# A change to a kernel

A Trainium2 kernel in Tile. Each change is traced through the code before it is run; then its result is given, and at the end why.

## The inputs

From the reference program:

~~~python
D_MODEL = 1024
BATCH = 1
SEQ = 1024
DEPTH = 1
EPS = 1e-6
POOL_WINDOWS = (2, 4, 8, 16)
N_POOL_GROUPS = len(POOL_WINDOWS)
POOL_WIDTH = D_MODEL // 2
POOL_GC = POOL_WIDTH // N_POOL_GROUPS
HEAD_DIM = 64
N_Q_HEADS = (D_MODEL // 2) // HEAD_DIM
N_KV_HEADS = 2
GROUP = N_Q_HEADS // N_KV_HEADS
ATTN_WIDTH = N_Q_HEADS * HEAD_DIM
KV_WIDTH = N_KV_HEADS * HEAD_DIM
WINDOW = 128
BLOCK = 128
NEG_INF = -1e30
ROPE_THETA = 500000.0
ROT_DIM = HEAD_DIM // 4
N_BRANCHES = 2
GATE_WIDTH = N_BRANCHES * D_MODEL
IN_SPLITS = (POOL_WIDTH, POOL_WIDTH + ATTN_WIDTH, POOL_WIDTH + ATTN_WIDTH + KV_WIDTH,
             POOL_WIDTH + ATTN_WIDTH + 2 * KV_WIDTH)
IN_WIDTH = POOL_WIDTH + ATTN_WIDTH + 2 * KV_WIDTH + GATE_WIDTH
D_FF = 4 * D_MODEL
kernel_name = "hybrid_pool_swa_sink_gated_block"
_drawn_inputs = setup_inputs
def setup_inputs(seed: int = 0) -> dict:
    key = jax.random.key(seed)
    ks = jax.random.split(key, 16)
    nrm = jax.random.normal
    f32 = jnp.float32
    def gain(k):
        return 1.0 + 0.1 * nrm(k, (DEPTH, D_MODEL), f32)
    return {
        "x": nrm(ks[0], (BATCH, SEQ, D_MODEL), f32),
        "g_mix_pre": gain(ks[1]),
        "w_in": nrm(ks[2], (DEPTH, D_MODEL, IN_WIDTH), f32) * D_MODEL ** -0.5,
        "b_in": 0.02 * nrm(ks[3], (DEPTH, IN_WIDTH), f32),
        "w_pool": nrm(ks[4], (DEPTH, N_POOL_GROUPS, POOL_GC, POOL_GC), f32) * POOL_GC ** -0.5,
        "pool_scale": 1.0 + 0.1 * nrm(ks[5], (DEPTH, POOL_WIDTH), f32),
        "attn_sinks": 0.5 * nrm(ks[6], (DEPTH, N_Q_HEADS), f32),
        "w_branch_pool": nrm(ks[7], (DEPTH, POOL_WIDTH, D_MODEL), f32) * POOL_WIDTH ** -0.5,
        "w_branch_attn": nrm(ks[8], (DEPTH, ATTN_WIDTH, D_MODEL), f32) * ATTN_WIDTH ** -0.5,
        "w_out": nrm(ks[9], (DEPTH, D_MODEL, D_MODEL), f32) * D_MODEL ** -0.5,
        "g_mix_post": gain(ks[10]),
        "g_mlp_pre": gain(ks[11]),
        "w_up": nrm(ks[12], (DEPTH, D_MODEL, D_FF), f32) * D_MODEL ** -0.5,
        "w_down": nrm(ks[13], (DEPTH, D_FF, D_MODEL), f32) * D_FF ** -0.5,
        "g_mlp_post": gain(ks[14]),
    }
def setup_inputs(seed=0):
    import zlib
    import numpy as np
    out = dict(_drawn_inputs(seed))
    spreads = {}
    factors = {'b_in': 3.3, 'attn_sinks': 8.0}
    for name, (base, spread) in spreads.items():
        noise = np.random.default_rng([zlib.crc32(name.encode()), seed]).standard_normal(out[name].shape)
        drawn = base * np.exp(spread * noise) if base else spread * noise
        out[name] = __import__('jax').numpy.asarray(drawn.astype(out[name].dtype))
    for name, factor in factors.items():
        out[name] = (out[name] * factor).astype(out[name].dtype)
    return out
~~~

## The kernel

This version passes the check below. Parts that the changes do not touch are left out, as marked.

~~~python
import numpy as np
from contextlib import ExitStack, nullcontext
import concourse.bass as bass
import concourse.tile as tile
from concourse import mybir
from concourse._compat import with_exitstack
F32 = mybir.dt.float32
F32R = mybir.dt.float32r
AF = mybir.ActivationFunctionType
ALU = mybir.AluOpType
AX = mybir.AxisListType
P = 128
S = 1024
D = 1024
NT = S // P
NK = D // P
# ... lines 17 to 19 left out
NH = 8
HD = 64
ROT = 16
THETA = 500000.0
F = 4096
NF = F // P
HEAD_ORDER = (0, 4, 1, 5, 2, 6, 3, 7)
# ... lines 27 to 44 stand in the diff
    cp = ctx.enter_context(tc.tile_pool(name="cp", bufs=1))
    bcp = ctx.enter_context(tc.tile_pool(name="bcp", bufs=2))
    st = ctx.enter_context(tc.tile_pool(name="st", bufs=3))
    wp = ctx.enter_context(tc.tile_pool(name="wp", bufs=6))
    sp = ctx.enter_context(tc.tile_pool(name="sp", bufs=3))
    psa_pool = tc.tile_pool(name="psa", bufs=1, space=bass.MemoryType.PSUM)
    psum = {"pool": psa_pool.__enter__(), "bufs": {"sc": 2, "mm": 4}}
    z_dram, y_dram, u_dram, s_dram = (spill[i:j] for i, j in ((0, 16), (16, 20), (20, 24), (24, 28)))
    cnt = [0]
    def nm(s):
        cnt[0] += 1
        return f"{s}_{cnt[0]}"
    def stage(shape):
        return st.tile([P] + shape, F32, tag="st", name=nm("st"))
    def wslot(shape):
        return wp.tile([P] + shape, F32R, tag="wh", name=nm("wh"))
    yp_pool = tc.tile_pool(name="yy", bufs=4, side="right")
    yy = yp_pool.__enter__()
    ga_ = ctx.enter_context(tc.tile_pool(name="ga", bufs=6))
    ap_pool = tc.tile_pool(name="ap", bufs=1)
    ap_ = ap_pool.__enter__()
    def at(tag, bufs, shape, dt=F32):
        return ap_.tile([P] + shape, dt, tag=tag, name=nm(tag), bufs=bufs)
    def bank(tag, shape=None):
        return psum["pool"].tile([P] + (shape or [512]), F32, tag=tag, name=nm(tag), bufs=psum["bufs"][tag])
    def small(n=8, tag="sm"):
        return sp.tile([P, n], F32, tag=tag, name=nm(tag))
    def flat(t):
        return t.rearrange("p a b -> p (a b)")
    def f32(ap):
        return ap.bitcast(F32)
    def split(hi, lo, src, eng=dve, first=None):
        if first is None:
            act.copy(hi, src)
        else:
            first.tensor_copy(hi, src)
        return eng.tensor_tensor(lo, src, f32(hi), ALU.subtract)
    def rsqrt(out_r, sums, n):
        s = small()
        act.activation(s[:, :n], sums, AF.Sqrt, scale=1.0 / D, bias=eps)
        ms = small()
        dve.tensor_scalar(ms[:, :n], sums, 1.0 / D, EPS, ALU.mult, ALU.add)
        r = small()
        dve.reciprocal(r[:, :n], s[:, :n])
        t = small()
        if n == 1:
            dve.scalar_tensor_tensor(t[:, :1], r[:, :1], r[:, :1], ms[:, :1], ALU.mult, ALU.mult)
        else:
            dve.tensor_tensor(t[:, :n], r[:, :n], r[:, :n], ALU.mult)
            dve.tensor_tensor(t[:, :n], t[:, :n], ms[:, :n], ALU.mult)
        dve.tensor_scalar(t[:, :n], t[:, :n], -0.5, 1.5, ALU.mult, ALU.add)
        dve.tensor_tensor(out_r, r[:, :n], t[:, :n], ALU.mult)
# ... lines 97 to 116 left out
    cst = cp.tile([P, C_N], F32, name="cst")
    vec = cp.tile([P, V_N], F32, name="vec")
    snk = cp.tile([P, NH], F32, name="snk")
    nsnk = cp.tile([P, NH], F32, name="nsnk")
    r1 = cp.tile([P, NT], F32, name="r1")
    eps = cp.tile([P, 1], F32, name="eps")
    zeros = nc.const_aps.tensor(0.0, [P, 512], F32).bitcast(F32R)
    ws_first = stage([768])
    nc.scalar.dma_start(ws_first[:, :512], w_qkv[0][:, :512])
    dve.memset(eps, EPS)
    pad = sp.tile([P, 32], F32, name="pad", bufs=1)
    dve.memset(pad, NEG)
    warm = small(1, "warm")
    act.activation(warm, eps, AF.Identity)
    ident = cst[:, C_ID:C_ID + P]
    from_prev = cst[:, C_MASK:C_MASK + P].bitcast(mybir.dt.uint32)
    own_t = cst[:, C_MASK + P:C_MASK + 2 * P]
    neg = pad[:, :1]
    def bcast(src, n):
        t = bcp.tile([P, 1024], F32, tag="bc", name=nm("bc"))
        nc.sync.dma_start(t[:, :n], src.unsqueeze(0).broadcast_to([P, n]))
        return t
    xpool = tc.tile_pool(name="xp", bufs=16, side="right", reuse_waits="tile")
# ... lines 140 to 223 stand in the diff
        a, b = pre[h] = stage([2, 2, 256]), stage([2, 2, 256])
        for t, c in ((a, 0), (b, 2)):
            for i in range(2):
                nc.sync.dma_start(t[:, i].rearrange("p m (k n) -> p m k n", n=P),
                                  w_ba[4 * h + i:4 * h + i + 3:2, :, c:c + 2, :].rearrange("m p k n -> p m k n"))
    def presum(h):
        (a11, a21), (a12, a22) = ([flat(t[:, i]) for i in range(2)] for t in pre[h])
# ... lines 231 to 239 left out
    def presum_store(h):
        a, b = pre.pop(h)
        for j, t in enumerate((b[:, 1], a[:, 0], b[:, 0], a[:, 1])):
            nc.sync.dma_start(s_dram[2 * h:2 * h + 2, :, 256 * j:256 * j + 256].rearrange("m p c -> p m c"), t)
    presum_load(0)
    khi = at("khi", 1, [S], F32R)
# ... lines 246 to 298 stand in the diff
    def wide(ap):
        return ap.unsqueeze(1).unsqueeze(1).broadcast_to([P, 2, 2, P])
    def score_all(n):
        for g in range(2):
            score(n, g)
    def score(n, g):
        qt = qts[n]
        k0 = max(n - 1, 0) * P
        nk = 2 * P if n else P
        if g == 0:
            scores[n] = at("s8", 3, [2, 4, P])
        s4 = scores[n][:, :, 2 * g:2 * g + 2, :]
        sb = bank("sc", [2, 2, 256])
        for i in range(2):
            m = 2 * g + i
            for j, (qx, kx) in enumerate(((0, klo), (1, khi), (0, khi))):
                for kv in range(2):
                    r = slice(kv * HD, (kv + 1) * HD)
                    pe.matmul(sb[:, kv, i, :nk], qt[r, qx, m * P:(m + 1) * P], kx[r, k0:k0 + nk],
                              start=j == 0, stop=j == 2)
        act.copy(s4, sb[:, :, :, nk - P:nk])
        prev[n, g] = s4, sb[:, :, :, :P] if n else wide(neg)
    prev, soft = {}, {}
    def score_prev(n, g):
        s4, other = prev.pop((n, g))
        dve.copy_predicated(s4, wide(from_prev), other)
    def softmax_max(n):
        s8 = scores[n].rearrange("p a b k -> p (a b) k")
# ... lines 327 to 331 left out
    def softmax_exp(n, heads):
        s8, nmx, es, den = soft[n]
# ... lines 334 to 337 left out
    def softmax_scale(n):
        s8, nmx, es, den = soft.pop(n)
# ... lines 340 to 343 left out
    def attend_t(n):
        s8 = scores.pop(n)
        pt = [at("s4", 4, [NH, P], F32R) for _ in range(2)]
        bs = bank("sc", [2, 4, P])
        for kv in range(2):
# ... lines 349 to 352 left out
    def attend_own(n):
        if n:
            pt = probs[n][0]
            pc = [at("s4", 4, [NH, P], F32R) for _ in range(2)]
            for t, s in zip(pc, pt):
                dve.tensor_tensor(t, f32(s), own_t.unsqueeze(1).broadcast_to([P, NH, P]), ALU.mult)
            probs[n] = pt, pc
    WINDOW = ((HD, 0), (3 * HD, 4 * HD))
    def attend_v(n):
        pt, pc = probs.pop(n)
        yt = yy.tile([P, 2, 512], F32, tag="y", name=nm("yt"))
        vp = ((vs[n - 1], pt), (dvs[n], pc)) if n else ((vs[0], pt),)
        yb = bank("sc", [2, 512])
        mms = [(kv, v, p, ph) for v, p in vp for ph in range(2) for kv in range(2)]
        for j, (kv, v, p, ph) in enumerate(mms):
            c = WINDOW[kv][ph]
            pe.matmul(yb[:, kv], v[:, c:c + P], p[ph][:, 4 * kv:4 * kv + 4].rearrange("p i q -> p (i q)"),
                      start=j < 2, stop=j >= len(mms) - 2)
        act.copy(flat(yt), flat(yb))
        for kv in range(2):
            attend_store(nc.sync, n, yt, kv, kv)
        halves[n] = yt
    halves = {}
    def attend_store(q, n, yt, kv, h, **how):
        q.dma_start(y_dram[:, kv * HD:(kv + 1) * HD, n * P:(n + 1) * P].rearrange("m p q -> p m q"),
                    yt[h * HD:(h + 1) * HD, kv, :].rearrange("p (m q) -> p m q", q=P), **how)
    def attend_sum(n):
# ... lines 380 to 390 stand in the diff
        hi, lo = wslot(shape), wslot(shape)
        split(hi, lo, ws)
        return hi, lo
    def mm_fm(bs, whi, wlo, rhs, nk):
        for k in range(nk):
            for th in range(2):
                for hl in range(2):
                    pe.matmul(bs[th], whi[:, k, :], rhs(k, hl, th), start=k == 0 and hl == 0, stop=False)
            for th in range(2):
                pe.matmul(bs[th], wlo[:, k, :], rhs(k, 0, th), start=False, stop=k == nk - 1)
    def xr(k, hl, th):
        return xs_[k][th][:, hl, :]
    OPERAND = {1: "B11", 2: "B21", 3: "B22", 4: "T4", 5: "T1", 6: "T2", 7: "T3"}
    class Pairs:
        def __init__(self, src, big, result, close_first, close0, close1, close_third):
            self.src, self.big, self.result = src, big, result
# ... lines 407 to 411 left out
        def load(self, f, t=None):
            t = stage([NK, P]) if t is None else t
            nc.sync.dma_start(t, self.src[f])
            self.raw[f] = t
        def operand(self, p, i):
            r0, r1_ = self.raw[2 * p], self.raw.get(2 * p + 1)
            if i in (5, 6, 3):
                if p not in self.sums:
                    self.sums[p] = ga_.tile([P, 2, 4, P], F32, tag="ga", name=nm("ws"))
                    dve.tensor_tensor(self.sums[p][:, 0], r1_[:, :4], r1_[:, 4:], ALU.add)
                src, s2 = self.sums[p][:, 0], self.sums[p][:, 1]
                if i == 6:
                    dve.tensor_tensor(s2, src, r0[:, :4], ALU.subtract)
                    src = s2
                elif i == 3:
                    src = r0[:, 4:]
                    dve.tensor_tensor(src, src, s2, ALU.subtract)
            elif i == 7:
                src = r0[:, :4]
                dve.tensor_tensor(src, r0[:, :4], r1_[:, :4], ALU.subtract)
            else:
                src = r0[:, :4] if i == 1 else r0[:, 4:] if i == 2 else r1_[:, 4:]
# ... lines 434 to 436 left out
        def both(self, p, i, j, src, tile_):
            hi, lo = tile_([2, 4, P]), tile_([2, 4, P])
# ... lines 439 to 442 left out
            t = self.sums[p] = ga_.tile([P, 2, 4, P], F32, tag="ga", name=nm("ws"))
# ... lines 444 to 457 left out
        def mm(self, b, p, i, kts=range(4), after=False):
# ... lines 459 to 472 left out
        def start(self, p, b, src=None):
# ... lines 474 to 534 left out
    def ar(shape):
        return ga_.tile([P] + shape, F32R, tag="ga", name=nm("ar"))
    def half(p, i):
        if i == 1:
            gt.f0[p] = ga_.tile([P, S], F32, tag="ga", name=nm("f0"))
# ... lines 540 to 549 left out
        act.copy(f[:, 512:] if i == 1 else f[:, :512], b)
        if i == 2:
            nc.sync.dma_start(f_spill(p), gt.f0.pop(p))
    def load_wb(gi):
        ws = stage([D])
        nc.sync.dma_start(ws, w_bp[gi])
        sc = vec[:, V_PS + gi:V_PS + gi + 1]
        def high():
            wb[gi] = wslot([D]), wslot([D])
            act.activation(wb[gi][0], ws, AF.Identity, scale=sc)
        def low():
            dve.scalar_tensor_tensor(wb[gi][1], ws, sc, f32(wb[gi][0]), ALU.mult, ALU.subtract)
        (lazy if gi > 1 else between[0]).extend((high, low))
    def wb_mm(gi):
        whi, wlo = wb[gi]
        t = ga_.tile([P, D], F32, tag="ga", name=nm("wt"))
        bs = [bank("mm") for _ in range(2)]
        for dj, b in enumerate(bs):
            if dj:
                yield 3 * 0.227
            for j, (ph, w) in enumerate(((0, whi), (1, whi), (0, wlo))):
                pe.matmul(b, wpts[0][:, ph, gi, :], w[:, dj * 512:(dj + 1) * 512], start=j == 0, stop=j == 2)
        for dj, b in enumerate(bs):
            act.copy(t[:, dj * 512:(dj + 1) * 512], b)
        nc.sync.dma_start(wbp_dram[:, :, gi, :].rearrange("m c n -> c m n"), t.rearrange("c (m n) -> c m n", n=P))
        yield 3 * 0.227
    wpts = []
    spilled = (8, 9, 0, 1, 2, 3, 4, 5)
# ... lines 578 to 603 stand in the diff
            if j == 0:
                between[0].append(lambda: gt.operand(*steps[1]))
                between[0].append(lambda: gt.operand(*steps[2]))
            between[0].append(lambda j=j: gt.operand(*steps[j + 3]))
            if i == 1:
                gt.load(2 * steps[j + 4][0])
# ... lines 610 to 612 left out
            yield from half(p, i)
            if j % 4 == 3:
                flush(lazy)
                yield from wb_mm(gi)
    stream = others()
    owed = [0.0]
    def fill(t):
        owed[0] += t
        while owed[0] > 0:
            c = next(stream, None)
            if c is None:
                owed[0] = 0.0
                return
            owed[0] -= c
    chains = {}
    def chain_start(gi):
        f = chains[gi][0]
        act.activation(f, f, AF.Identity, bias=vec[:, V_BU + gi:V_BU + gi + 1])
        chains[gi] = f, 1
    def chain_steps(gis):
        for gi in gis:
            f, step = chains[gi]
            w = WINDOWS[gi]
            if gi % 2 == 0:
                t = g32([S])
# ... lines 638 to 644 stand in the diff
            dve.tensor_copy(t[:, :step], f[:, :step])
            if step == 1:
                chain_u.append((gi, f))
            chains[gi] = t, 2 * step
    chain_u = []
    def chain_neg():
        if chain_u:
            gi, f = chain_u.pop(0)
            act.activation(f, f, AF.Identity, scale=-1.0 * WINDOWS[gi])
            nc.scalar.dma_start(u_dram[gi], f)
    pool_raw = {}
    def pool_diff(gi):
        w, (t, step) = WINDOWS[gi], chains.pop(gi)
        dve.scalar_tensor_tensor(t[:, :w - 1], t[:, :w - 1], 1.0 * w, cst[:, C_CNT:C_CNT + w - 1], ALU.mult, ALU.mult)
        nc.gpsimd.dma_start(t, u_dram[gi], accum_op=ALU.add)
        pool_raw[gi] = t
    def pool_split(gi, tile_):
        hi, lo = ysp[gi] = [flat(tile_([2, 512])) for _ in range(2)]
        t, r = pool_raw.pop(gi), 1.0 / WINDOWS[gi]
        act.activation(hi, t, AF.Identity, scale=r)
        dve.scalar_tensor_tensor(lo, t, r, f32(hi), ALU.mult, ALU.subtract)
    def gate_first(f, b):
        act.copy(f, b)
    def gate_close(m, f):
        gate_finish(m, f)
    def gate_finish(m, f):
        dve.tensor_tensor(f, f, rb, ALU.mult)
# ... lines 672 to 676 left out
        act.activation(f, f, AF.Sigmoid, bias=vec[:, V_BG + m:V_BG + m + 1])
# ... lines 678 to 682 left out
    def gate_result():
        return flat(yy.tile([P, 2, 512], F32, tag="y", name=nm("z")))
# ... lines 685 to 687 left out
    def load_x(kt, place):
        for k in (kt, 4 + kt):
            t = place()
            nc.sync.dma_start(t, xt[k])
            raw_x.setdefault(kt, []).append(t)
    def scale_gate(kt):
        a = raw_x[kt][0]
        act.activation(a, a, AF.Identity, scale=vec[:, V_G + kt:V_G + kt + 1])
    def sum_gate(kt):
        gb = vec[:, V_G + 4 + kt:V_G + 5 + kt]
        a0, a1, b0, b1 = (t[:, th * 512:(th + 1) * 512] for t in raw_x[kt] for th in range(2))
# ... lines 699 to 702 left out
    def split_gate(kt, place):
        for names, src in zip((("T1", "T3"), ("T4", "T2")), raw_x.pop(kt)):
            hi, lo = place(), place()
            split(flat(hi), flat(lo), src)
            for i, n in enumerate(names):
                gt.X[n][kt] = hi[:, i, :], lo[:, i, :]
    for kt in range(4):
        for n, (k, th) in (("B11", (kt, 0)), ("B21", (4 + kt, 0)), ("B22", (4 + kt, 1))):
# ... lines 711 to 744 stand in the diff
        softmax_exp(0, range(3, 8))
        score_prev(1, 0)
# ... lines 747 to 753 stand in the diff
        wpts.append(wpt)
        fill(3.7)
        for n in range(NT):
            attend_t(n)
            attend_own(n)
            if n == 0:
                presum(1)
            flush(due[0])
            if n + 1 < NT:
                early = 1.0 if n > 2 else 0.0
                softmax_exp(n + 1, range(4))
                fill(early)
                softmax_exp(n + 1, range(4, 8))
# ... lines 767 to 772 stand in the diff
                hurry[0] = False
            else:
                fill(4.0)
                split_gate(0, lambda: xp.tile([P, 2, 512], F32R, tag="x", name=nm("T")))
            if n == 6:
                scale_gate(0)
# ... lines 779 to 784 left out
            hurry[0] = n < NT - 3
            fill(1.2 if n < NT - 1 else 0.0)
            hurry[0] = False
            if n + 2 < NT:
                score_all(n + 2)
                if n == 0:
                    presum(1)
                score_prev(n + 2, 0)
                score_prev(n + 2, 1)
            if n == 2:
# ... lines 795 to 804 stand in the diff
            if n + 2 < NT:
                softmax_max(n + 2)
            if n:
                attend_sum(n - 1)
        gt.sums56(8)
        gt.sums37(8)
        fill(1e3)
# ... lines 812 to 816 left out
        attend_sum(NT - 1)
    ap_pool.__exit__(None, None, None)
    psa_pool.__exit__(None, None, None)
    psum["pool"] = ctx.enter_context(tc.tile_pool(name="ps", bufs=4, space=bass.MemoryType.PSUM,
                                                reuse_waits="tile"))
    psum["bufs"] = {"at": 4, "mm": 4}
    gp_pool = tc.tile_pool(name="gp", bufs=17, reuse_waits="tile")
# ... lines 824 to 828 left out
    def g_place():
        return g32([S])
    def load_f0(p):
        f = gt.f0[p] = ga_.tile([P, S], F32, tag="ga", name=nm("f0")) if 1 <= p <= 7 else g32([S])
# ... lines 833 to 835 left out
    def xp_tile(shape):
        return xp.tile([P] + shape, F32R, tag="x", name=nm("wx"))
# ... lines 838 to 840 left out
    with tc.manual_schedule(engines={mybir.EngineType.PE, mybir.EngineType.DVE, mybir.EngineType.Activation,
                                     mybir.EngineType.SP}):
        load_x(1, g_place)
        load_x(2, g_place)
        gt.m1(6, bank("mm"), ga_.tile([P, S], F32, tag="ga", name=nm("f0")))
        gt.split37(8, wslot)
        gt.split56(8, wslot)
        gt.m1(7, bank("mm"), ga_.tile([P, S], F32, tag="ga", name=nm("f0")))
# ... lines 849 to 859 left out
        held = g32([2, 512])
# ... lines 861 to 912 left out
    def attn_lo(name, o):
        hi, lo = attn[name]
# ... lines 915 to 922 left out
        act.activation(flat(t), flat(t), AF.Identity, scale=-1.0)
# ... lines 924 to 928 left out
    def yp_tile(shape):
        return xp.tile([P] + shape, F32R, tag="x", name=nm("yp"))
# ... lines 931 to 936 left out
    with tc.manual_schedule(engines=MANUAL):
# ... lines 938 to 942 left out
        gt.mm(gt.chain[0], 0, 6, after=True)
# ... lines 944 to 949 left out
        gt.mm(gt.chain[0], 0, 7, after=True)
# ... lines 951 to 1024 left out
        hi = wslot([NK, P])
        act.copy(flat(hi), flat(ba_sums[p]))
        ba_sums[p] = ba_sums[p], hi
    def ba_sums_lo(p):
        q, hi = ba_sums.pop(p)
        lo = wslot([NK, P])
        dve.tensor_tensor(flat(lo), flat(q), flat(f32(hi)), ALU.subtract)
        ba_put(p, (5, 6, 3, 7), hi, lo)
    def ba_mm(b, p, i, after=False):
# ... lines 1034 to 1044 left out
        ba_mm(b, p, 2, after=True)
        dve.tensor_tensor(z[:, U], z[:, U], b, ALU.mult)
    def ba_m6(p):
        ba_f[p] = ga_.tile([P, S], F32, tag="ga", name=nm("fv"))
# ... lines 1049 to 1061 left out
        ba_mm(b, p, 4, after=True)
# ... lines 1063 to 1065 left out
        ba_mm(b, p, 3, after=True)
        dve.tensor_tensor(f, f, b, ALU.add)
        dve.tensor_tensor(z[:, V], z[:, V], f, ALU.mult)
    with tc.manual_schedule(engines=MANUAL):
# ... lines 1070 to 1080 left out
        gt.mm(c, 6, 4, after=True)
# ... lines 1082 to 1084 left out
        gt.mm(e, 6, 3, after=True)
# ... lines 1086 to 1100 left out
        gt.mm(b7, 7, 4, after=True)
# ... lines 1102 to 1108 left out
        gt.mm(b5, 7, 3, after=True)
# ... lines 1110 to 1161 left out
        act.activation(dst, src, AF.Identity, scale=-1.0)
# ... lines 1163 to 1166 left out
    def merged(m):
        zp = zm[m]
        first, second = zp[:, :512], zp[:, 512:]
        if m < 4:
            if m % 2 == 0:
                s3raw.append(ga_.tile([P, 2, 512], F32, tag="ga", name=nm("s3")))
# ... lines 1173 to 1180 left out
    def sum4(k):
        first = zm[4 + k][:, :512]
# ... lines 1183 to 1185 left out
    def wo_split(name, c, src, tile_):
        hi, lo = tile_(name + "h"), tile_(name + "l")
# ... lines 1188 to 1199 left out
    def wo_early(name):
        return yy.tile([P, D], F32R, tag="y", name=nm(name))
    def wraw(shape):
        return wp.tile([P] + shape, F32, tag="wh", name=nm("qr"))
# ... lines 1204 to 1214 left out
        for th in range(2):
# ... lines 1216 to 1220 left out
    with tc.manual_schedule(engines=MANUAL):
# ... lines 1222 to 1251 left out
    xqpool = tc.tile_pool(name="xq", bufs=4, side="right", reuse_waits="tile")
    xq = xqpool.__enter__()
    opool = tc.tile_pool(name="wo", bufs=12, side="right", reuse_waits="tile")
# ... lines 1255 to 1258 left out
    junk_b = bcp.tile([P, D], F32, tag="bc", name="junk_b")
# ... lines 1260 to 1273 left out
    def wo_mm(bs, a, w, after=False):
# ... lines 1275 to 1330 left out
        tmp = ga_.tile([P, 2, 512], F32, tag="ga", name=nm("tt"))
# ... lines 1332 to 1334 left out
        act.activation(t3, b12, AF.Identity, scale=g1)
# ... lines 1336 to 1344 left out
    def both_splits(n1, n2, kt, src):
        hi, lo = (yy.tile([P, 2, 512], F32R, tag="y", name=nm(n1)) if kt == 0 else
                  fp.tile([P, 2, 512], F32R, tag="T", name=nm(n1)) for _ in range(2))
# ... lines 1348 to 1355 left out
    def up_close0(m, f):
        act.activation(f[:, 512:], f[:, 512:], AF.Relu)
        act.activation(f, f, AF.Square)
        def store():
# ... lines 1360 to 1363 left out
            s4 = (g32([S]) if m < 2 * NF0 else bcp.tile([P, S], F32, tag="bc", name=nm("s4")))
# ... lines 1365 to 1388 left out
            else:
                q.dma_start(fd[:, 0, :], f[:, :512])
                hi, lo = g[:, :512], f[:, 512:]
# ... lines 1392 to 1394 left out
            def last_part():
                hi, lo = s4[:, :512], s4[:, 512:]
# ... lines 1397 to 1425 left out
    with tc.manual_schedule(engines=MANUAL):
# ... lines 1427 to 1443 left out
        def s12(k):
            hi, lo = gr([D]), gr([D])
# ... lines 1446 to 1482 left out
    with tc.manual_schedule(engines={mybir.EngineType.PE}):
# ... lines 1484 to 1536 left out
    fpool = tc.tile_pool(name="fp", bufs=12, side="right", reuse_waits="tile")
# ... lines 1538 to 1552 left out
        up.m1(p, bank("mm"), bcp.tile([P, S], F32, tag="bc", name=nm("f0")) if p < 6 else None)
# ... lines 1554 to 1556 left out
    with tc.manual_schedule(engines={mybir.EngineType.PE}):
# ... lines 1558 to 1616 left out
    up.rest(0, ga_.tile([P, S], F32, tag="ga", name="f1_first"), b6, b7, bank("at"), done=(6, 7),
            b4=bank("mm"))
    for p in range(1, NP):
        first = p < NF0
# ... lines 1621 to 1670 left out
    rpool = tc.tile_pool(name="rp", bufs=16, side="right", reuse_waits="tile")
    rp = rpool.__enter__()
    dl = ctx.enter_context(tc.tile_pool(name="dl", bufs=16, reuse_waits="tile"))
# ... lines 1674 to 1683 left out
    def held(name, dt=F32):
# ... lines 1685 to 1690 left out
    def later(name, s_):
# ... lines 1692 to 1742 left out
        tt = res["T", s_] = (bcp.tile([P, 4, 256], F32, tag="bc", name=nm("T")) if s_ == NS - 1 else
                             dl.tile([P, 4, 256], F32, tag="x", name=nm("T"), bufs=9))
# ... lines 1745 to 1761 left out
    PARTS = {1: (0, 0, 2, 0), 2: (0, 2, 2, 2), 3: (1, 2, 2, 3), 4: (0, 3, 3, 3), 5: (1, 0, 3, 0), 6: (1, 1, 3, 2),
# ... lines 1763 to 1767 left out
    def quarters_mm(i, s_):
# ... lines 1769 to 1778 left out
        for q in order:
            fs, fk, ws, wk = PARTS[q]
            for t in range(2):
                for j, (fh, wh) in enumerate(PASSES):
                    pe.matmul(part[q][:, t, :], o[fs][fh][:, fk, t * P:(t + 1) * P], o[ws][wh][:, wk, :],
                              start=q not in onto and (s_, t, j) == (0, 0, 0), stop=(s_, t, j) == (NS - 1, 1, 2),
                              skip_group_check=q in onto)
# ... lines 1786 to 1802 left out
    def down_mm(i, s_, bs, after, order, last=(NS - 1, 1)):
# ... lines 1804 to 1810 left out
        squared.append(act.activation(junk, v, AF.Square, scale=ROOT_D, accum_out=sq[:, dj, n:n + 1]))
# ... lines 1812 to 1901 left out
        for name, first, n in LOADS:
# ... lines 1903 to 1938 left out
    def down_step(j, i, s_):
# ... lines 1940 to 1975 left out
        for t in range(4):
            if i == 1:
                act.copy(u[t], bs[t])
            elif i == 2:
                act.copy(c11[t], bs[t])
            elif i == 4:
                n = 4 + t
                late = [(s2, k2, t2) for s2, t2 in LATE_ORDER[t] for k2 in range(2)]
                if t == 3:
                    down_mm(i, s_, bs, False, late[:-2], late[-3])
                    with tc.manual_schedule(engines=CORE):
# ... lines 1987 to 1994 left out
    with tc.manual_schedule(engines={mybir.EngineType.DVE}):
        for j in range(1, AHEAD):
            operands(*steps[j])
        for j, step in enumerate(steps[:-1]):
            down_step(j, *step)
    down_step(len(steps) - 1, *steps[-1])
    rpool.__exit__(None, None, None)
def _layout(inputs):
    a = {k: np.asarray(v) for k, v in inputs.items()}
# ... lines 2004 to 2011 stand in the diff
    x = a["x"][0]
    consts = np.zeros((P, C_N), f)
    consts[:, C_ID:C_ID + P] = np.eye(P, dtype=f)
    consts[:, C_MASK:C_MASK + P] = np.triu(np.ones((P, P), f), 1)
# ... lines 2016 to 2023 stand in the diff
        b_in[:512].reshape(4, P).T,
# ... lines 2025 to 2030 stand in the diff
        ("x", x.reshape(NT, P, D)),
# ... lines 2032 to 2042 stand in the diff
        ("w_bp", a["w_branch_pool"][0].reshape(4, P, D)),
        ("w_ba", fm(a["w_branch_attn"][0].reshape(NH, HD, D)[list(HEAD_ORDER)].reshape(512, D), 8)),
        ("w_o", a["w_out"][0].reshape(NK, P, D)),
        ("w_up", fm(a["w_up"][0], NF)),
        ("w_dn", a["w_down"][0].reshape(NF, P, D)),
    ]
def kernel(**inputs):
# ... lines 2050 to 2053 left out
    for name, arr in _layout(inputs):
        arrays[f"in_{name}_dram"] = np.ascontiguousarray(arr)
        args.append(nc.dram_tensor(f"in_{name}_dram", arr.shape, F32, kind="ExternalInput").ap())
    x1 = nc.dram_tensor("x1_dram", (NT, P, D), F32, kind="Internal").ap()
    spill = nc.dram_tensor("spill_dram", (28, P, S), F32, kind="Internal").ap()
    wbp = nc.dram_tensor("wbp_dram", (8, P, 4, P), F32, kind="Internal").ap()
    fd = nc.dram_tensor("f_dram", (NF // 2, P, 9, 512), F32, kind="Internal").ap()
    out = nc.dram_tensor("out_0_dram", (NT, P, D), F32, kind="ExternalOutput").ap()
    with tile.TileContext(nc) as tc:
        block_kernel(tc, *args, x1, spill, wbp, fd, out)
    r = run_bass_kernel_spmd(nc, [arrays], core_ids=[0])
    return r.results[0]["out_0_dram"].reshape(1, S, D)
~~~

## The check

Each version is built for the chip and then run in the instruction-level simulator with its race detector on. The run must end, and the outputs must be finite and agree with the reference within bounds. A version can fail by a data race, a semaphore race, a deadlock, NaN or inf, wrong values, a read of memory that it has not written, or a refusal by the build. The simulator fills memory that was never written with NaN and refuses most reads of bytes that still belong to an earlier tile. Tile gives a tile its slot at its first write; tiles of one tag take their slots in the order in which the code first writes them, while other ready work may be reordered; a deadlock over slots is found when the kernel is built.

## Change 1, to the kernel above

~~~diff
--- before.py
+++ after.py
@@ -27,18 +27,17 @@
 PASSES = ((0, 0), (0, 1), (1, 0))
 C_ID = 0
 C_MASK = C_ID + P
-C_COS = C_MASK + 2 * P
-C_SIN = C_COS + NT * 8
-C_CNT = C_SIN + NT * 8
+C_CNT = C_MASK + 2 * P
 C_N = C_CNT + 16
 V_G = 0
 V_BU = V_G + 8
 V_BG = V_BU + 4
 V_PS = V_BG + 16
 V_ONE = V_PS + 4
-V_N = V_ONE + 1
+V_BQ = V_ONE + 1
+V_N = V_BQ + 6
 @with_exitstack
-def block_kernel(ctx: ExitStack, tc, xt, x, consts, vecs, sinks, b_qkv, g_post, g_mlp, g_mlp_post,
+def block_kernel(ctx: ExitStack, tc, xt, x, consts, vecs, sinks, rot, g_post, g_mlp, g_mlp_post,
                  w_qkv, w_u, w_g, w_pool, w_bp, w_ba, w_o, w_up, w_dn, x1_dram, spill, wbp_dram, f_dram, out):
     nc = tc.nc
     act, dve, pool, pe = nc.scalar, nc.vector, nc.gpsimd, nc.tensor
@@ -140,84 +139,90 @@
     xp = xpool.__enter__()
     xs_ = []
     wq, wkv = [], []
-    def mm_q(n, k, bq):
-        for j, (xh, h) in enumerate(PASSES):
-            pe.matmul(bq, xs_[k][n // 4][:, xh, n % 4 * P:(n % 4 + 1) * P], wq[k][:, h, :],
-                      start=k == 0 and j == 0, stop=k == NK - 1 and j == 2)
-    def bkv_of(n):
-        return bkv[n // 2 * 2][:, n % 2, :] if n < 4 else bkv[n][:, 0, :]
-    def mm_kv(n, k, joint=False):
-        for j, (xh, h) in enumerate(PASSES):
-            pe.matmul(bkv_of(n), xs_[k][n // 4][:, xh, n % 4 * P:(n % 4 + 1) * P],
-                      wkv[k // 2][:, h, k % 2, :], start=k == 0 and j == 0 and not (joint and n % 2),
-                      stop=k == NK - 1 and j == 2 and not (joint and n % 2 == 0))
-    bq01, bq23 = bank("sc", [2, 512]), bank("sc", [2, 512])
-    bq = {0: bq01[:, 0, :], 1: bq01[:, 1, :], 2: bq23[:, 0, :], 3: bq23[:, 1, :]}
+    def w_in_of(f, k, h):
+        return wq[k][:, h, f * P:(f + 1) * P] if f < 4 else wkv[k // 2][:, h, k % 2, (f - 4) * P:(f - 3) * P]
+    def mm_in(f, th, k, a=0, b=512):
+        for j, (wh, xh) in enumerate(PASSES):
+            pe.matmul(b_in[f, th][:, a:b], w_in_of(f, k, wh), xs_[k][th][:, xh, a:b],
+                      start=k == 0 and j == 0 and a == 0, stop=k == NK - 1 and j == 2, skip_group_check=b < 512 or a > 0)
+    b_in = {}
+    for f in (0, 2):
+        t = bank("sc", [2, 512])
+        b_in[f, 0], b_in[f + 1, 0] = t[:, 0, :], t[:, 1, :]
     bz = bank("mm")
-    bkv = {0: bank("mm", [2, 256]), 2: bank("mm", [2, 256])}
+    for f in (4, 5):
+        b_in[f, 0] = bank("mm")
     for j in range(9):
         pe.matmul(bz, zeros[:, :P], zeros, start=j == 0, stop=j == 8)
-    def scaled(t, xs, gk, th, a, b):
-        src = xs[:, th * 512 + a:th * 512 + b]
-        act.activation(t[:, 0, a:b], src, AF.Identity, scale=gk)
-        dve.scalar_tensor_tensor(t[:, 1, a:b], src, gk, f32(t[:, 0, a:b]), ALU.mult, ALU.subtract)
-    later = []
+    def scaled(k, th, xs, a=0, b=512):
+        t, gk = xs_[k][th], vec[:, V_G + k:V_G + k + 1]
+        act.activation(t[:, 0, a:b], xs[:, a:b], AF.Identity, scale=gk)
+        dve.scalar_tensor_tensor(t[:, 1, a:b], xs[:, a:b], gk, f32(t[:, 0, a:b]), ALU.mult, ALU.subtract)
     ssq = small()
-    def square_row(n):
-        t = at(*(("qkv", 3) if n % 2 == 0 else ("s4", 4)), [S])
+    def square_row(n, t):
         nc.sync.dma_start(t, x[n])
         act.activation(t, t, AF.Square, accum_out=ssq[:, n:n + 1])
-    for k in range(NK):
-        xs = at("s4", 4, [S])
-        ws = stage([768]) if k else ws_first
-        if k < 2:
+    rb = bcp.tile([P, 1024], F32, tag="bc", name="rb_all")
+    tv = bcp.tile([P, 1024], F32, tag="bc", name="tv")
+    def make_rb(th):
+        c, n = slice(th * 512, (th + 1) * 512), slice(4 * th, 4 * th + 4)
+        rsqrt(r1[:, n], ssq[:, n], 4)
+        row = z_dram[0][0][c]
+        nc.gpsimd.dma_start(row.rearrange("(n p) -> p n", p=P), r1[:, n])
+        nc.gpsimd.dma_start(rb[:, c], row.unsqueeze(0).broadcast_to([P, 512]))
+    with tc.manual_schedule(engines={mybir.EngineType.PE}):
+        for k in range(NK):
+            if k % 2 == 0:
+                xs = at("s4", 4, [S])
+                wkv.append(ga_.tile([P, 2, 2, 256], F32R, tag="ga", name=nm("wkv")))
+            xk = xs[:, k % 2 * 512:(k % 2 + 1) * 512]
+            ws = stage([768]) if k else ws_first
             if k == 0:
                 nc.sync.dma_start(vec, vecs)
-            for a, b in ((0, 256), (256, 512)) if k == 0 else ((0, 512),):
-                nc.sync.dma_start(xs[:, a:b], xt[k][:, a:b])
-            if k:
+                for a, b in ((0, 256), (256, 512)):
+                    nc.sync.dma_start(xk[:, a:b], xt[k][:, a:b])
+                nc.sync.dma_start(ws[:, 512:], w_qkv[k][:, 512:])
+            else:
+                nc.sync.dma_start(xk, xt[k][:, :512])
                 nc.sync.dma_start(ws, w_qkv[k])
+            xs_.append([xp.tile([P, 2, 512], F32R, tag="x", name=nm("x")) for _ in range(2)])
+            q = wslot([2, 512]) if k < 6 else ga_.tile([P, 2, 512], F32R, tag="ga", name=nm("wq"))
+            kv = wkv[-1]
+            wq.append(q)
+            if k == 0:
+                split(q[:, 0, :], q[:, 1, :], ws[:, :512], first=dve)
+                scaled(k, 0, xk, 0, 256)
+                scaled(k, 0, xk, 256, 512)
             else:
-                nc.sync.dma_start(ws[:, 512:], w_qkv[k][:, 512:])
-            later.append((k, xs))
-        else:
-            nc.sync.dma_start(xs, xt[k])
-            nc.sync.dma_start(ws, w_qkv[k])
-            if k == 2:
-                for i, t in later:
-                    nc.sync.dma_start(t[:, 512:], xt[i][:, 512:])
-        halves_ = [xp.tile([P, 2, 512], F32R, tag="x", name=nm("x")) for _ in range(2)]
-        gk = vec[:, V_G + k:V_G + k + 1]
-        q = wslot([2, 512]) if k < 6 else ga_.tile([P, 2, 512], F32R, tag="ga", name=nm("wq"))
-        if k % 2 == 0:
-            wkv.append(ga_.tile([P, 2, 2, 256], F32R, tag="ga", name=nm("wkv")))
-        kv = wkv[-1]
-        first = k == 0
-        if first:
-            split(q[:, 0, :], q[:, 1, :], ws[:, :512], first=dve)
-        for a, b in ((0, 256), (256, 512)) if first else ((0, 512),):
-            scaled(halves_[0], xs, gk, 0, a, b)
-        if not first:
-            split(q[:, 0, :], q[:, 1, :], ws[:, :512])
-        split(kv[:, 0, k % 2, :], kv[:, 1, k % 2, :], ws[:, 512:])
-        if k >= 2:
-            scaled(halves_[1], xs, gk, 1, 0, 512)
-        xs_.append(halves_)
-        wq.append(q)
+                scaled(k, 0, xk)
+                split(q[:, 0, :], q[:, 1, :], ws[:, :512])
+            split(kv[:, 0, k % 2, :], kv[:, 1, k % 2, :], ws[:, 512:])
+            if k == 0:
+                for a in (0, 256):
+                    for f in range(4):
+                        mm_in(f, 0, k, a, a + 256)
+            elif k < 6:
+                for f in range(4):
+                    mm_in(f, 0, k)
+            if k < 6:
+                for f in (4, 5):
+                    mm_in(f, 0, k)
+        for f in (4, 5, 0, 1, 2, 3):
+            for k in (6, 7):
+                mm_in(f, 0, k)
         for n in range(4):
-            mm_q(n, k, bq[n])
-        for n in range(4):
-            mm_kv(n, k, joint=True)
-        if k == 2:
-            for i, t in later:
-                scaled(xs_[i][1], t, vec[:, V_G + i:V_G + i + 1], 1, 0, 512)
-        if k >= 5:
-            square_row(k - 5)
-    for n in range(3, NT):
-        square_row(n)
+            square_row(n, at("qkv", 3, [S]) if n < 3 else at("s4", 4, [S]))
+        make_rb(0)
+        for k in range(NK):
+            if k % 2 == 0:
+                xs = flat(yy.tile([P, 2, 512], F32, tag="y", name=nm("xs")))
+            nc.sync.dma_start(xs[:, k % 2 * 512:(k % 2 + 1) * 512], xt[k][:, 512:])
+            scaled(k, 1, xs[:, k % 2 * 512:(k % 2 + 1) * 512])
+        for n in range(4, NT):
+            square_row(n, at("s8", 3, [2, 4, P]).rearrange("p a b k -> p (a b k)") if n < 7 else at("s4", 4, [S]))
+        make_rb(1)
     nc.sync.dma_start(cst, consts)
     nc.sync.dma_start(snk, sinks.unsqueeze(0).broadcast_to([P, NH]))
-    bq_b = bcast(b_qkv, 768)
     dve.tensor_scalar(nsnk, snk, -1.0, None, ALU.mult)
     pre = {}
     def presum_load(h):
@@ -246,53 +251,68 @@
     klo = at("klo", 1, [S], F32R)
     vs, dvs = {}, {}
     qts = {}
-    tfs = {}
-    def tf_of(n):
-        if n not in tfs:
-            tfs[n] = flat(yy.tile([P, 2, 512], F32, tag="y", name=nm("tf"))) if n in (2, 3, 7) else at("qkv", 3, [1024])
-        return tfs[n]
-    def pre_q(n):
-        dve.scalar_tensor_tensor(tf_of(n)[:, :512], bq[n], r1[:, n:n + 1], bq_b[:, :512], ALU.mult, ALU.add)
-    def pre_kv(n):
-        dve.scalar_tensor_tensor(tf_of(n)[:, 512:768], bkv_of(n), r1[:, n:n + 1], bq_b[:, 512:768], ALU.mult, ALU.add)
-    def rotate(n):
-        tf = tf_of(n)
-        t = tf[:, :768].rearrange("p (h d) -> p h d", d=HD)
-        c = cst[:, C_COS + 8 * n:C_COS + 8 * n + 8].unsqueeze(1).unsqueeze(1).broadcast_to([P, 10, 2, 8])
-        s = cst[:, C_SIN + 8 * n:C_SIN + 8 * n + 8].unsqueeze(1).unsqueeze(1).broadcast_to([P, 10, 2, 8])
-        rot = t[:, :10, :ROT].rearrange("p h (a b) -> p h a b", a=2)
-        a = tf[:, 768:928].rearrange("p (h a b) -> p h a b", a=2, b=8)
-        b = sp.tile([P, 10, 2, 8], F32, tag="rb", name=nm("rb"), bufs=1)
-        eng = pool if n else dve
-        eng.tensor_tensor(a, rot, c, ALU.mult)
-        eng.tensor_tensor(b, rot, s, ALU.mult)
-        eng.tensor_tensor(rot[:, :, 0, :], a[:, :, 0, :], b[:, :, 1, :], ALU.subtract)
-        eng.tensor_tensor(rot[:, :, 1, :], a[:, :, 1, :], b[:, :, 0, :], ALU.add)
-    vfs = {}
+    raw_r, raw_q = {}, {}
+    def raw_in(f, th):
+        if f == 4:
+            raw_r[th] = at("qkv", 3, [2, 512])
+        elif f == 0:
+            raw_q[th] = [yy.tile([P, 2, 512], F32, tag="y", name=nm("q")) if th else at("qkv", 3, [2, 512])]
+        elif f == 2:
+            raw_q[th].append(at("qkv", 3, [2, 512]))
+    def raw_of(f, th):
+        return raw_r[th][:, f - 4, :] if f > 3 else raw_q[th][f // 2][:, f % 2, :]
+    def close_in(f, th):
+        raw_in(f, th)
+        t = raw_of(f, th)
+        dve.tensor_tensor(t, b_in.pop((f, th)), rb[:, th * 512:(th + 1) * 512], ALU.mult)
+        act.activation(t, t, AF.Identity, bias=vec[:, V_BQ + f:V_BQ + f + 1])
+    NR = 80
+    tables, turned, raw_k = {}, {}, {}
+    def load_table(th):
+        tables[th] = at("s4", 4, [2, 512])
+        nc.sync.dma_start(tables[th][:NR], rot[th])
+    def turn(th, eng):
+        t, tab = raw_r[th][:NR], tables.pop(th)
+        turned[th] = [at("s4", 4, [2, 512])[:NR] for _ in range(2)]
+        for i, o in enumerate(turned[th]):
+            eng.tensor_tensor(o, t, tab[:NR, i, :].unsqueeze(1).broadcast_to([NR, 2, 512]), ALU.mult)
+    def turn_end(th, eng):
+        t, (a, b) = raw_r[th][:NR], turned.pop(th)
+        eng.tensor_tensor(t[:, 0], a[:, 0], b[:, 1], ALU.subtract)
+        eng.tensor_tensor(t[:, 1], a[:, 1], b[:, 0], ALU.add)
+    MOVES = ((0, 0, 16, 56), (1, 0, 8, 48), (1, 8, 16, 72))
+    def rows_in(q, th, dst, m):
+        for i, a, b, to in MOVES:
+            q.dma_start(dst[to:to + b - a], raw_r[th][16 * m + a:16 * m + b, i, :])
+    def keys_rest(q, th):
+        t = raw_k[th] = at("s4", 4, [2, 512])[:, 0, :]
+        q.dma_start(t[:48], raw_r[th][NR:, 0, :])
+        q.dma_start(t[NR:], raw_r[th][NR:, 1, :])
+    def values_out(q, th, m):
+        q.dma_start(tv[32 * m:32 * m + 32, th * 512:(th + 1) * 512], raw_of(m, th)[48:80])
+    def split_k(th):
+        c = slice(th * 512, (th + 1) * 512)
+        split(khi[:, c], klo[:, c], raw_k.pop(th))
     def split_v(src, tag, bufs):
         t = at(tag, bufs, [6, HD], F32R)
         pool.memset(f32(t[:, ::5, :]), 0.0)
         split(t[:, 1::3, :], t[:, 2:4, :], src, pool, pool)
         return flat(t)
-    def post_qkv(n):
-        tf = tfs.pop(n)
-        t = tf[:, :768].rearrange("p (h d) -> p h d", d=HD)
-        bt, bk = bank("mm"), bank("mm")
-        for m in range(4):
-            pe.transpose(bt[:, m * P:(m + 1) * P], tf[:, m * P:(m + 1) * P], ident)
-        pe.transpose(bk[:, :P], tf[:, 512:640], ident)
-        qt = at("qt", 2, [2, 512], F32R)
-        split(qt[:, 0, :], qt[:, 1, :], bt)
-        ks = slice(n * P, (n + 1) * P)
-        split(khi[:, ks], klo[:, ks], bk[:, :P])
-        qts[n] = qt
-        vf = at("vf", 3, [2, HD])
-        pool.tensor_copy(vf, t[:, 10:12, :])
-        vfs[n] = vf
+    def split_q(n):
+        qt = qts[n] = at("qt", 2, [2, 512], F32R)
+        for i, src in enumerate(raw_q[n // 4]):
+            hi, lo = (qt[:, h, i * 256:(i + 1) * 256].rearrange("p (m k) -> p m k", k=P) for h in range(2))
+            split(hi, lo, src[:, :, n % 4 * P:(n % 4 + 1) * P])
+    def post_v(n):
+        b = bank("mm")
+        t = tv[:, n * P:(n + 1) * P]
+        pe.transpose(b[:, :P], t, ident)
+        act.copy(t, b[:, :P])
+        vf, old = (tv[:, i * P:(i + 1) * P].rearrange("p (h d) -> p h d", d=HD) for i in (n, max(n - 1, 0)))
         vs[n] = split_v(vf, "v", 4)
         if n:
             dv = at("df", 1, [2, HD])
-            pool.tensor_tensor(dv, vf, vfs.pop(n - 1), ALU.subtract)
+            pool.tensor_tensor(dv, vf, old, ALU.subtract)
             dvs[n] = split_v(dv, "dv", 3)
     scores = {}
     SCALE = HD ** -0.5
@@ -380,11 +400,6 @@
         yt = halves.pop(n)
         for kv in range(2):
             attend_store(nc.gpsimd, n, yt, kv, 1 - kv, accum_op=ALU.add)
-    rb = bcp.tile([P, 1024], F32, tag="bc", name="rb_all")
-    def make_rb():
-        row = z_dram[0][0]
-        nc.sync.dma_start(row.rearrange("(n p) -> p n", p=P), r1)
-        nc.sync.dma_start(rb, row.unsqueeze(0).broadcast_to([P, S]))
     def load_w(src, shape):
         ws = stage(shape)
         nc.sync.dma_start(ws, src)
@@ -578,26 +593,27 @@
     def f_spill(p):
         return u_dram[2 * p - 16] if p > 7 else z_dram[2 * p]
     def others():
-        for n in range(4, NT):
-            bq[n] = bank("mm")
+        for f in (4, 5, 0, 1, 2, 3):
+            b_in[f, 1] = bank("mm")
             for k in range(NK):
-                mm_q(n, k, bq[n])
-                if n == NT - 1 and k == 3:
+                mm_in(f, 1, k)
+                if f == 3 and k == 3:
                     flush(between[0])
                     flush(between[1])
                 if k == NK - 1:
-                    pre_q(n)
+                    close_in(f, 1)
+                    if f == 5:
+                        keys_rest(nc.sync, 1)
+                        turn(1, pool)
+                        turn_end(1, pool)
+                        rows_in(nc.sync, 1, raw_k[1], 4)
+                    elif f < 4:
+                        values_out(nc.sync, 1, f)
+                        rows_in(nc.sync, 1, raw_of(f, 1), f)
                 yield 3 * 0.227
-            if n == 5:
+            if f == 2:
                 gt.load(2 * spilled[0])
                 between[0].append(lambda: gt.operand(spilled[0], 1))
-            bkv[n] = bank("mm", [1, 256])
-            for k in range(NK):
-                mm_kv(n, k)
-                if k == NK - 1:
-                    pre_kv(n)
-                    rotate(n)
-                yield 3 * 0.12
         gt.load(2 * spilled[1])
         steps = [(p, i) for p in spilled + (6, 7) for i in (1, 2)]
         for j, (p, i) in enumerate(steps[:16]):
@@ -638,7 +654,7 @@
             elif 2 * step < w:
                 t = ga_.tile([P, S], F32, tag="ga", name=nm("t"))
             elif gi == 1:
-                t = bq_b
+                t = tv
             else:
                 t = gate_result()
             dve.tensor_tensor(t[:, step:], f[:, step:], f[:, :S - step], ALU.add)
@@ -711,34 +727,41 @@
             gt.X[n][kt] = xs_[k][th]
     LOW, HIGH = range(4), range(4, 8)
     with tc.manual_schedule(engines={mybir.EngineType.PE, mybir.EngineType.DVE, mybir.EngineType.Activation}):
-        rsqrt(r1, ssq[:, :NT], NT)
-        make_rb()
+        load_table(0)
+        close_in(4, 0)
+        close_in(5, 0)
+        turn(0, dve)
+        keys_rest(nc.sync, 0)
+        load_table(1)
+        for m in (0, 1):
+            close_in(m, 0)
+            values_out(nc.scalar, 0, m)
+        turn_end(0, dve)
+        rows_in(nc.sync, 0, raw_k[0], 4)
+        for m in (2, 3):
+            close_in(m, 0)
+            values_out(nc.scalar, 0, m)
+        for m in (0, 1):
+            rows_in(nc.sync, 0, raw_of(m, 0), m)
+        for m in (2, 3):
+            rows_in(nc.scalar, 0, raw_of(m, 0), m)
         act.activation(warm, r1[:, :1], AF.Exp)
-        for n in range(4):
-            pre_kv(n)
-        pre_q(0)
-        rotate(0)
-        fill(5.7)
-        pre_q(1)
-        rotate(1)
-        pre_q(2)
-        rotate(2)
-        pre_q(3)
-        rotate(3)
-        post_qkv(0)
-        fill(3.2)
+        fill(5.4)
+        split_k(0)
+        split_q(0)
+        fill(3.4)
         score_all(0)
         presum(0)
         score_prev(0, 0)
         score_prev(0, 1)
         softmax_max(0)
-        fill(1.7)
-        post_qkv(1)
+        post_v(0)
+        split_q(1)
+        fill(2.2)
         presum(0)
         wps = stage([4, P])
         nc.sync.dma_start(wps, w_pool)
         presum_load(1)
-        fill(0.7)
         softmax_exp(0, range(3))
         fill(2.5)
         score_all(1)
@@ -747,7 +770,7 @@
         score_prev(1, 1)
         fill(0.7)
         softmax_scale(0)
-        post_qkv(2)
+        post_v(1)
         softmax_max(1)
         wpt = yy.tile([P, 2, 4, P], F32R, tag="y", name="wpt")
         split(wpt[:, 0], wpt[:, 1], wps)
@@ -767,6 +790,8 @@
                 softmax_scale(n + 1)
                 if n != 2:
                     flush(lazy)
+                if n + 2 < NT:
+                    split_q(n + 2)
                 fill((5.0 if n == 1 else 4.4) - early)
                 hurry[0] = True
                 fill(1.4)
@@ -795,10 +820,11 @@
                 flush(lazy)
             flush(due[1])
             fill({5: 2.0, 6: 2.6, 7: 0.0}.get(n, 0.6))
-            if n + 3 < NT:
-                post_qkv(n + 3)
+            if n + 2 < NT:
+                post_v(n + 2)
             if n == 4:
                 load_x(0, lambda: at("qkv", 3, [S]))
+            if n == 5:
                 gt.load(16, at("qkv", 3, [NK, P]))
             if n == 6:
                 gt.load(17, yy.tile([P, NK, P], F32, tag="y", name="r17"))
@@ -2004,8 +2030,14 @@
     f = np.float32
     c = np.ascontiguousarray
     w_in, b_in = a["w_in"][0], a["b_in"][0]
-    q = w_in[:, 512:1024].reshape(D, NH, HD)[:, HEAD_ORDER, :].reshape(D, 512)
-    bq = b_in[512:1024].reshape(NH, HD)[list(HEAD_ORDER)].reshape(512)
+    def tiles(w):
+        q, k, v = w[:, :512].reshape(-1, NH, HD), w[:, 512:640].reshape(-1, 2, HD), w[:, 640:]
+        ts = [np.concatenate([q[:, m, ROT:], v[:, 32 * m:32 * m + 32], q[:, 4 + m, ROT:]], axis=1) for m in range(4)]
+        h = ROT // 2
+        for g, (i, j) in enumerate(((slice(0, h), slice(h, ROT)), (slice(h, ROT), slice(0, h)))):
+            ts.append(np.concatenate([p for m in range(4) for p in (q[:, m, i], q[:, 4 + m, j])]
+                                     + [k[:, 0, i], k[:, 1, j], k[:, g, ROT:]], axis=1))
+        return np.concatenate(ts, axis=1)
     def fm(w, nm_):
         kk = w.shape[0] // P
         return c(w.reshape(kk, P, nm_, P).transpose(2, 1, 0, 3))
@@ -2016,8 +2048,9 @@
     consts[:, C_MASK + P:C_MASK + 2 * P] = np.triu(np.ones((P, P), f))
     inv = f(THETA) ** (-np.arange(0, ROT, 2, dtype=f) / f(ROT))
     ang = np.arange(S, dtype=f)[:, None] * inv[None, :].astype(f)
-    for col, t in ((C_COS, np.cos(ang)), (C_SIN, np.sin(ang))):
-        consts[:, col:col + NT * 8] = t.reshape(NT, P, 8).transpose(1, 0, 2).reshape(P, NT * 8)
+    cos, sin = (np.tile(t(ang).T, (10, 1)).astype(f) for t in (np.cos, np.sin))
+    sin *= np.where(np.arange(80) // 8 % 2, f(-1.0), f(1.0))[:, None]
+    rot = np.stack([np.stack([t[:, 512 * i:512 * i + 512] for t in (cos, sin)], axis=1) for i in range(2)])
     consts[:, C_CNT:C_CNT + 16] = (f(1.0) / np.arange(1, 17, dtype=f))[None, :]
     vecs = np.concatenate([
         a["g_mix_pre"][0].reshape(8, P).T,
@@ -2025,6 +2058,7 @@
         b_in[1280:].reshape(16, P).T,
         a["pool_scale"][0].reshape(4, P).T,
         np.ones((P, 1), f),
+        tiles(b_in[None, 512:1280]).reshape(6, P).T,
     ], axis=1)
     return [
         ("xt", c(x.T).reshape(NK, P, S)),
@@ -2032,11 +2066,11 @@
         ("consts", consts),
         ("vecs", c(vecs)),
         ("sinks", c(a["attn_sinks"][0])),
-        ("b_qkv", c(np.concatenate([bq, b_in[1024:1280]]))),
+        ("rot", c(rot)),
         ("g_post", a["g_mix_post"][0]),
         ("g_mlp", a["g_mlp_pre"][0]),
         ("g_mlp_post", a["g_mlp_post"][0]),
-        ("w_qkv", c(np.concatenate([q, w_in[:, 1024:1280]], axis=1)).reshape(NK, P, 768)),
+        ("w_qkv", c(tiles(w_in[:, 512:1280])).reshape(NK, P, 768)),
         ("w_u", fm(w_in[:, :512], 4)),
         ("w_g", fm(w_in[:, 1280:], 16)),
         ("w_pool", c(a["w_pool"][0].transpose(2, 0, 1))),
~~~

### Trace

1. The diff in order:
   - Constants: `C_COS`/`C_SIN` go, `V_BQ` adds 6 columns, argument `b_qkv` becomes `rot`.
   - Projection: token-major `mm_q`/`mm_kv` become feature-major `mm_in`, on PSUM tags `sc` (2 tiles of 2 banks) and `mm` (4 banks).
   - Row statistics: `square_row` takes its tile. `make_rb` runs per half inside the load phase, using `ssq`, `r1`, `rb`, `z_dram` and tag `sm`. `tv` takes the second `bc` slot.
   - Post-processing: `raw_in`, `close_in`, `turn`, `rows_in`, `keys_rest`, `values_out`, `split_k`, `split_q`, `post_v`, on tags such as `qkv`, `s4`, `y`, `mm`.
   - The old whole-width `make_rb` is removed.
   - `others` is rewritten for half 1. The chain buffer `bq_b` becomes `tv`.
   - The schedule calls the new functions.
   - `_layout`: `tiles`, `rot`, bias columns.

2. Layout. Is the head permutation the same for q and k? Tile m<4 holds q[m,16:] in rows 0-47, v in 48-79 and q[4+m,16:] in 80-127. Tiles 4 and 5 hold 8-row blocks: even blocks have x1 in tile 4 and x2 in tile 5, odd blocks the reverse. `MOVES` puts x2,x1 at 48-63 for kv 0 and x2,x1 at 64-79 for kv 1. `keys_rest` puts k0 rest at 0-47 and k1 rest at 80-127, and `rows_in(...,4)` places rows 64-79 by the same moves. Q and k agree.

3. Rotation sign. Even block: t0 = x1·cos − x2·sin, t1 = x2·cos + x1·sin. Odd block has negated sin: t0 = x2·cos + x1·sin, t1 = x1·cos − x2·sin. Both are correct. `rot` is [2,80,2,512], which fits `tables[th][:NR]`. The compute slices start at partition 0, and moves to other partitions go by DMA.

4. Bias and vectors. The widths 8+4+16+4+1+6 equal `V_N` = 39. `tiles(b_in[None, 512:1280])` gives 768 values, 6 columns of 128. Legal.

5. PSUM. In half 0, `b_in` for f 0-3 takes two `sc` tiles (4 banks), and `bz` and f 4, 5 take three of four `mm` banks: 7 of 8 banks. The k=0 pieces start only at `a == 0`. That start clears the bits of the whole bank (the Trainium skill's PSUM page: the zero region is the 2 KiB bank), and columns 256-511 then find clear bits and overwrite. The order a=0 before a=256 holds per f in the loop, and PE is manually scheduled.

6. `tv` as chain buffer. Could `t = tv` overwrite values before `post_v(7)`? `chain_steps` for even gi uses `g32`, which belongs to `gp_pool`, opened after the attention loop. The exact calls are left out; nothing printed puts the gi=1 step earlier.

7. Tag `sm`. `sp` has `bufs=3`, and `small()` passes no `bufs`, so tag `sm` has 3 slots. `rsqrt` makes four such tiles: `s`, `ms`, `r`, `t`. `ssq = small()` is a fifth user of the same tag. Does each get a slot?
   - Before the change, `rsqrt(r1, ssq[:, :NT], NT)` ran once. `ssq` slot 0, `s` slot 1, `ms` slot 2. Then `r` needs a slot; `ssq` has had its last reader (the `ms` instruction), so slot 0 is free. `t` takes the slot of `s` after the reciprocal. This closes.
   - After the change, `make_rb(0)` runs after `square_row(0..3)`. `ssq` is slot 0, and `s` (written by `act.activation(s[:, :n], sums, AF.Sqrt...)`) is slot 1. `ms` (`dve.tensor_scalar(ms[:, :n], sums, ...)`) is slot 2.
   - Then `dve.reciprocal(r[:, :n], s[:, :n])` makes the first write of `r`. A free slot is needed before it.

8. Which of the three can be released before that reciprocal?
   - Slot 1, `s`: its last reader is this reciprocal itself.
   - Slot 2, `ms`: its reader is `dve.tensor_tensor(t[:, :n], t[:, :n], ms[:, :n], ALU.mult)`, which needs `t`, computed from `r`.
   - Slot 0, `ssq`: it still receives `accum_out=ssq[:, n:n + 1]` for n = 4..7, and is read by `rsqrt(r1[:, n], ssq[:, n], 4)` in `make_rb(1)`. Its release depends on all these accessors. The second call must first write new `s` and `ms` tiles of tag `sm`, which come after `r` in first-write order.
   
   So `r` waits for `ssq`, `ssq` waits for the second `rsqrt`, and that waits for slots behind `r`. Four tiles must live at once in three slots. Writing only half the columns does not help, since the slot belongs to the whole tile. Reordering does not help either: moving `ms` later still leaves `r`, `ms` and `ssq` holding all three slots, `t` then needs a fourth once `s` is gone, unless `s` is released first; with code order kept for first writes, `ms` precedes `r` anyway.

9. Correction to the last clause: with code order `s`, `ms`, `r`, the block is already at `r`; the alternative order is not open. The cycle does not depend on timing.

10. Half 1 keys. Who writes `khi[:, 512:]`? `split_k` is the only printed writer, and the new code calls only `split_k(0)`. In `others`, the f == 5 branch runs `keys_rest`, `turn`, `turn_end` and `rows_in` into `raw_k[1]`, and no `split_k(1)` follows. Unchanged left-out lines would not name a new function. The last score before trouble is n=3, with columns 256-511. `score(4, g)` reads `khi[r, 384:640]`, of which 512-639 are never written. That would be an unwritten read in the simulator, after a successful build.

11. Other slots. `raw_q[1]` for f=2 needs a `qkv` slot freed by `split_q(3)`, issued at n=1. Printed fills before that total about 25.5, short of the 27.2 at which f=2 closes, so this looks meant to fit; left-out fills may add. `raw_r[1]` takes the slot of `raw_r[0]` after its `rows_in`. DRAM row `z_dram[0][0]` is written and read on disjoint halves by one queue, and Tile orders write and read.

12. Forecast: two faults stand. The slot cycle on `sm` in `make_rb(0)` is certain on every schedule and is met when the kernel is built. The unwritten second half of `khi`/`klo` would be met only in the run. The first met should be the deadlock.

Verdict before the run: it deadlocks (chance of passing: 3 in 100).

### Result

The version deadlocked.

~~~text
DeadlockException: Deadlock detected!
Tile v_180_1208 (needed by I-1209, InstMemset from kernel.py::298) is waiting for a slot of tag 'v' of pool 'ap' (bufs=4); all of that tag's slots are held by v_104_721, v_123_887, v_153_1056, v_91_613.
Tile dv_182_1214 (needed by I-1215, InstMemset from kernel.py::298) is waiting for a slot of tag 'dv' of pool 'ap' (bufs=3); all of that tag's slots are held by dv_106_727, dv_125_893, dv_155_1062.
Tile sm_54_396 (needed by I-397, InstReciprocal from kernel.py::87) is waiting for a slot of tag 'sm' of pool 'sp' (bufs=3); all of that tag's slots are held by sm_52_392, sm_53_394, sm_8_112.
Tile st_98_657 (needed by I-659, InstDMACopy from kernel.py::232) is waiting for a slot of tag 'st' of pool 'st' (bufs=3); all of that tag's slots are held by st_68_462, st_69_463, st_97_655.
If the tiles on a line above must be live at the same time, raise bufs= for their tag or give some of them another tag.
  line 2096, in kernel: with tile.TileContext(nc) as tc:
~~~

## Trying a fix

Steps 7 and 8 found this: `sm_54_396`, wanted by `InstReciprocal`, is `r`; its holders `sm_8_112`, `sm_52_392` and `sm_53_394` are `ssq`, `s` and `ms`. `ssq` needs its own tag. The missing `split_k(1)` of step 10 is mended too.

~~~diff
--- before.py
+++ after.py
@@ -159,5 +159,5 @@
         act.activation(t[:, 0, a:b], xs[:, a:b], AF.Identity, scale=gk)
         dve.scalar_tensor_tensor(t[:, 1, a:b], xs[:, a:b], gk, f32(t[:, 0, a:b]), ALU.mult, ALU.subtract)
-    ssq = small()
+    ssq = sp.tile([P, 8], F32, tag="ssq", name=nm("ssq"), bufs=1)
     def square_row(n, t):
         nc.sync.dma_start(t, x[n])
@@ -793,4 +793,6 @@
                 if n + 2 < NT:
                     split_q(n + 2)
+                if n == 0:
+                    split_k(1)
                 fill((5.0 if n == 1 else 4.4) - early)
                 hurry[0] = True
~~~

With `ssq` apart, `s`, `ms` and `r` fit three slots and `t` takes that of `s`. The f == 5 close is the 16th step of `others`, reached inside `fill(2.2)`, so `raw_k[1]` exists at n = 0; `split_k(1)` there frees its `s4` slot before `attend_own(1)` and fills the keys before `score(4, g)`. The removed tables leave room for 32 bytes. Left-out fills could still close f = 2 before `split_q(3)`. Chance of passing: 62 in 100.

The patched version stopped with an error in the simulator.

~~~text
RuntimeError: I-176: start=False matmul into sc_3_98 outside an open accumulation group in that PSUM bank (none started, already stopped, or the data belongs to another group): missing start=True?
~~~

### A second try, on top of the first

The first try's cause held: the build now ends and another fault that it hid shows. `sc_3_98` is the first `sc` tile, made for f = 0 and 1; by a count of tiles and instructions I-176 is likely the first full-width matmul of k = 1 on f = 0, with start=False and the check on. At k = 0 both pieces carry `skip_group_check`, so the checked matmul finds no open group, or finds columns that no group owns. The flag on `mm_in`, brought in by the change, is the fault. The removed `mm_kv` opened a bank at one half, went on with start=False in the other without the flag, and passed; `quarters_mm` does likewise for q outside `onto`. The repair is to put the k = 0 pieces into the checked group. Every other call is full width already.

~~~diff
--- before.py
+++ after.py
@@ -145,5 +145,5 @@
         for j, (wh, xh) in enumerate(PASSES):
             pe.matmul(b_in[f, th][:, a:b], w_in_of(f, k, wh), xs_[k][th][:, xh, a:b],
-                      start=k == 0 and j == 0 and a == 0, stop=k == NK - 1 and j == 2, skip_group_check=b < 512 or a > 0)
+                      start=k == 0 and j == 0 and a == 0, stop=k == NK - 1 and j == 2)
     b_in = {}
     for f in (0, 2):
~~~

The a = 0 piece now opens the bank's group, the a = 256 piece writes into it over cleared bits, and k = 1 to 7 add at full width until the one stop. The check is widened, not eased. New is the mix of half and full widths in one group, which no passing line shows. Later faults in the run, such as unwritten bytes or wrong values, have not yet been reached. Chance of passing: 70 in 100.

The patched version passed the check.

The run passes, which bears out both cures together; it was not made on a chip. `ssq` in its own tag cures the slot cycle, which the second run already showed, since its build ended. Dropping the flag leaves every matmul, its `start` and its `stop` as they were: the program does the same, and only the check is quiet. So the flag that the second try calls the fault was wrong for the check alone. Of the change only the flag is given up. `split_k(1)` was never run without its neighbours, so its place and need are not proven alone. The try's doubt about `split_q(3)` guessed at left-out lines.

## Why change 1 failed

The rule is from the code and the message: a tile keeps its slot until its last accessor, the writes and the read still ahead of it included. Before the change, `rsqrt(r1, ssq[:, :NT], NT)` ran once, and `ms` was the last reader of `ssq`, so its slot was free for `r`.

The second rule is the simulator's: a checked start=False matmul needs an accumulation group open in its bank that the check knows of. Before the change `mm_q` and `mm_kv` left the check on throughout.

On a chip. The build stops while the instructions are being ordered, so no program exists and nothing reaches a chip.

The trace in hindsight. The forecast of a deadlock was right, and steps 7 and 8 decided it. Step 8 weighs moving `ms`; step 9 closes that. Step 5's count holds: `psa` reserves two two-bank `sc` slots and four `mm` slots, 8 banks, of which 7 are in use. But it did not weigh `skip_group_check`, which stopped the next run, so step 12's two faults were one short. Step 10's second fault is mended in the patched version; its failure was not run. Steps 6 and 11 rest partly on left-out lines. Step 11's 27.2 is slightly off: `fill` runs a chunk before subtracting its cost, so f=2, in the fortieth chunk, closes once the fills pass 39 × 0.681, about 26.6; 25.5 is still short of that.

To carry over. When a change gives a tile a later access, as by splitting one pass over a statistics tile into two, count the slots of its tag at each first write before that access: the tile now holds its slot through them all.
